# State-space mixer, gated attention and two gated feed-forward layers, forward pass

A Trainium2 kernel in Tile, and a series of changes to it. Each change is traced through the code, then its result is given.

`stream` walks one list of weight units: each is loaded on `nc.sync` into one of six `wraw` buffers, split on ScalarE and VectorE into a high and a low F32R part, and multiplied on TensorE into PSUM banks, `acc` banks for the wide units. Between the pieces, `Flow` advances generators from three first-in first-out queues, `urgent`, `mid` and `lazy`, which emit the normalisation, activation, transpose and residual work. `pair` replaces some row groups of two neighbouring blocks by seven products over quarter blocks, with partial results in four `mis` banks; in the gate and up products of the feed-forward layers two sums of weights per group are formed in DRAM by accumulating DMAs. Under `tc.manual_schedule()` each engine issues its instructions in the order in which the code writes them; beyond that, instructions are ordered by the data dependencies of their tiles and by the slots of each tag: four for `tok`, four `mis` banks, fifteen for `slot`.

## The inputs

The reference program's inputs, by name, type and shape:

~~~text
x: float32 [1, 256, 2048]
a_norm_w: float32 [1, 2048]
a_in_proj: float32 [1, 2048, 10304]
a_conv_w: float32 [1, 4, 6144]
a_conv_b: float32 [1, 6144]
a_dt_bias: float32 [1, 64]
a_A_log: float32 [1, 64]
a_D: float32 [1, 64]
a_gnorm_w: float32 [1, 4096]
a_out_proj: float32 [1, 4096, 2048]
kv_norm_w: float32 [2048]
w_kvf: float32 [2048, 4112]
b_f: float32 [16]
k_norm_w: float32 [128]
b_norm_w: float32 [1, 2048]
w_q: float32 [1, 2048, 2048]
q_norm_w: float32 [1, 128]
w_o: float32 [1, 2048, 2048]
ffn_norm_w: float32 [2, 2048]
w_gate_up: float32 [2, 2048, 11264]
w_down: float32 [2, 5632, 2048]
~~~

## The kernel

This version passes the check below. Parts that the changes do not touch are left out, as marked.

~~~python
from collections import deque
from contextlib import ExitStack
import concourse.bass as bass
import concourse.tile as tile
from concourse import mybir
from concourse.masks import make_identity, make_upper_triangular
from concourse._compat import with_exitstack
F32 = mybir.dt.float32
F32R = mybir.dt.float32r
AF = mybir.ActivationFunctionType
ALU = mybir.AluOpType
AX = mybir.AxisListType
PSUM = bass.MemoryType.PSUM
DRAM = bass.MemoryType.DRAM
P = 128
T = 256
NT = T // P
DM = 2048
KD = DM // P
NB = 512
DI = 4096
G = 8
NH = 64
HPG = NH // G
HD = 64
DFF = 5632
NFB = DFF // NB
AH = 16
EPS = 1e-6
SCALE = 128.0 ** -0.5
BIG = 1e30
KT = 4
WOUT, DN0, DN1 = (4, 6), (3, 7), (3, 6, 9)
WARM = 9
RAW = 6
SPL = 4
PACE = 8
LAT = 0.4
STEP = 1.3
AHEAD = (4.0, 4.0, 4.0)
C_AN, C_F0, C_KV, C_BN, C_F1 = 0, 16, 32, 48, 64
C_GN = 80
C_QW, C_KW = 112, 113
C_CW = 114
NCOLS = C_CW + 48 * 5
R_DTB, R_AL, R_D, R_BF = 0, 64, 128, 192
NROWS = 208
class Do(tuple):
    def __add__(self, other):
        return Do(tuple(self) + tuple(other))
def E(us):
    return Do((("E", us, None),))
def V(us):
    return Do((("V", us, None),))
def A(us, table=None):
    return Do((("A", us, table),))
def Q(us):
    return Do((("Q", us, None),))
EXP, SILU = "exp", "silu"
SYNC = object()
EVAC = object()
class Task:
    def __init__(self, gen, queue, ready=0.0):
        self.gen, self.queue, self.ready = gen, queue, ready
        self.done, self.evac, self.sync, self.on, self.last = False, False, False, None, "E"
class Flow:
    def __init__(self):
        self.urgent, self.mid, self.lazy = deque(), deque(), deque()
        self.at = {"E": 0.0, "A": 0.0, "V": 0.0, "Q": 0.0}
        self.table, self.current = None, None
    def spawn(self, gen, queue=None):
        q = self.urgent if queue is None else queue
        t = Task(gen, q, max(self.at["E"], self.current.ready if self.current else 0.0))
        q.append(t)
        return t
    def work(self, eng, us, ready=0.0, table=None):
        if table is not None and table != self.table:
            self.table = table
            us += 1.3
        self.at[eng] = max(self.at[eng], ready) + us
        return self.at[eng]
# ... lines 82 to 99 left out
    def waits(self, t):
        if t.on is not None and t.on.done:
            t.ready = max(t.ready, t.on.ready)
            t.on = None
        return t.on is not None
    def pump(self):
        for q, ahead in ((self.urgent, AHEAD[0]), (self.mid, AHEAD[1]), (self.lazy, AHEAD[2])):
            while q:
                t = q[0]
                now = self.at["E"]
                if t.done:
                    q.popleft()
                elif self.waits(t) or t.ready > now + (-LAT if t.sync else ahead):
                    break
                elif max(self.at["A"], self.at["V"]) > now + ahead:
                    return
                else:
                    self.advance(t)
    def finish_all(self, lazy=True):
        for q in (self.urgent, self.mid, self.lazy) if lazy else (self.urgent, self.mid):
            while q:
                self.finish(q[-1])
                q.popleft()
    def finish(self, t, evac=False):
        while not (t.evac if evac else t.done):
            first = t.queue[0]
            if first.done:
                t.queue.popleft()
            elif self.waits(first):
                self.finish(first.on)
            else:
                self.advance(first)
class Slot:
    def __init__(self, summed=False):
        self.tile, self.task, self.summed, self.sums, self.adder = None, None, summed, None, None
class Unit:
    def __init__(self, blk, kg, src, width, ks, step=2):
        self.blk, self.kg, self.src, self.width, self.ks = blk, kg, src, width, ks
        self.pieces = [list(range(a, min(a + step, len(ks)))) for a in range(0, len(ks), step)]
        self.raw, self.dead = None, False
class Sum:
    def __init__(self, one, other):
        self.one, self.other, self.tile, self.made = one, other, None, False
class Block:
    def __init__(self, xs, done, fills=None, wcol=None):
        self.xs, self.done, self.fills, self.wcol = xs, done, fills, wcol
        self.units, self.ps, self.task, self.after = [], None, None, None
class Cross:
    def __init__(self, left, right, parts, made):
        self.left, self.right, self.parts, self.made, self.ps = left, right, parts, made, {}
        self.order = "fdcaegb" if made else "dgacebf"
class Group:
    def __init__(self, cross, units, x, first, last):
        self.cross, self.units, self.x, self.first, self.last = cross, units, x, first, last
@with_exitstack
def kernel_body(ctx: ExitStack, tc: tile.TileContext, xT_d, x_d, cols_d, rows_d, wdt_d, win_d,
# ... lines 156 to 158 left out
    const = ctx.enter_context(tc.tile_pool(name="const", bufs=1))
    slots = ctx.enter_context(tc.tile_pool(name="slots", bufs=15))
    wraw = ctx.enter_context(tc.tile_pool(name="wraw", bufs=RAW))
    wspl = ctx.enter_context(tc.tile_pool(name="wspl", bufs=SPL))
    work = ctx.enter_context(tc.tile_pool(name="work", bufs=4))
    phase = ctx.enter_context(tc.tile_pool(name="phase", bufs=1))
    small = ctx.enter_context(tc.tile_pool(name="small", bufs=4))
    acc = ctx.enter_context(tc.tile_pool(name="acc", bufs=4, space=PSUM))
    mis = ctx.enter_context(tc.tile_pool(name="mis", bufs=4, space=PSUM))
    dram = ctx.enter_context(tc.tile_pool(name="dram", bufs=1, space=DRAM))
    uid = [0]
    def nm(s):
        uid[0] += 1
        return f"{s}_{uid[0]}"
    def slot(shape, dtype=F32, name="sl"):
        return slots.tile(shape, dtype, tag="slot", name=nm(name))
    def bank(shape):
        return mis.tile(shape, F32, tag="mis", name=nm("mis"))
    def tok(name):
        return work.tile([P, NB], F32, tag="tok", name=nm(name))
    def tiny(width, name):
        return small.tile([P, width], F32, tag=f"{name}{width}", name=nm(name))
    flow = Flow()
    spawn = flow.spawn
    def split_hi(hi, src, scal=None):
        if scal is None:
            nc.scalar.copy(out=hi, in_=src)
        else:
            nc.scalar.activation(hi, src, AF.Copy, scale=scal)
    def split_lo(hi, lo, src, scal=None):
        if scal is None:
            nc.vector.tensor_tensor(out=lo, in0=src, in1=hi.bitcast(F32), op=ALU.subtract)
        else:
            nc.vector.scalar_tensor_tensor(out=lo, in0=src, scalar=scal, in1=hi.bitcast(F32),
                                           op0=ALU.mult, op1=ALU.subtract)
    def split(hi, lo, src, scal=None):
        split_hi(hi, src, scal)
        split_lo(hi, lo, src, scal)
    cols = const.tile([P, NCOLS], F32, name="cols")
    rows = const.tile([P, NROWS], F32, name="rows")
    nc.sync.dma_start(out=cols, in_=cols_d)
    table = const.tile([P, 8], F32, name="table")
    nc.vector.memset(table, 0.0)
    nc.scalar.copy(out=table, in_=table)
    ident = const.tile([P, P], F32, name="ident")
    make_identity(nc, ident)
    triu = const.tile([P, P], F32, name="triu")
    make_upper_triangular(nc, triu)
    ones = const.tile([P, P], F32, name="ones")
    nc.gpsimd.memset(ones, 1.0)
    mhalf = const.tile([P, 4], F32, name="mhalf")
    nc.gpsimd.memset(mhalf, -0.5)
    amask = const.tile([P, 2, P], F32, name="amask")
# ... lines 212 to 214 left out
    h = const.tile([P, NT, DM], F32, name="h")
    def col(i):
        return cols[:, i:i + 1]
    blocks = []
    sums = []
    def halves(b, kg, src, ks):
        w = src.rearrange("p (k n) -> p k n", n=NB)
        return [Unit(b, kg, w[:, 2 * i:2 * i + 2], NB, ks[i]) for i in range(2)]
    def wide(xs, src, done, fills=None, wcol=None):
        b = Block(xs, done, fills, wcol)
        for kg in range(len(xs)):
            b.units += halves(b, kg, src[kg], ([0, 1], [2, 3]))
        blocks.append(b)
    def narrow(xs, src, width, done, wcol=None):
        b = Block(xs, done, None, wcol)
        b.units.append(Unit(b, 0, src, width, list(range(KT * len(xs))), NB // width))
        blocks.append(b)
    def pair(xs, sources, done, fills, crossed, parts, made=False):
        both = [Block(xs, d, f) for d, f in zip(done, fills)]
        x = Cross(*both, parts, made)
        order, rights = [], []
        for kg in range(len(xs)):
            us = [halves(b, kg, src[kg], ([0, 2], [1, 3])) for b, src in zip(both, sources)]
            if kg in crossed:
                if not (made and kg > crossed[0]):
                    order += rights
                    rights = []
                (b11, b21), (b12, b22) = us
                if made:
                    c, a = Sum(b22.src, b12.src), Sum(b22.src, b21.src)
                    sums.extend((c, a))
                    first = {"f": b12, "d": b21, "c": Unit(None, kg, c, NB, [1, 3]),
                             "a": Unit(None, kg, a, NB, [1, 3]), "g": b11}
                else:
                    first = {"d": b21, "g": b11, "+": b22, "f": b12}
                order.append(Group(x, first, xs[kg], kg == crossed[0], kg == crossed[-1]))
            else:
                for b, u in zip(both, us):
                    b.units += u
                order += us[0]
                rights += us[1]
        if made and len(crossed) > 1:
            n = next(i for i in range(len(order) - 1, 0, -1) if isinstance(order[i], Group))
            both[0].after = order.pop(n)
            order.append(both[0].after)
        blocks.append(order + rights)
    def next_sum(n=1):
        for _ in range(n):
            i = next((i for i, v in enumerate(sums) if not v.made), None)
            if i is None:
                return
            for v in sums[i:i + 2]:
                if v.tile is None:
                    v.tile = dram.tile([P, 2, NB], F32, name=nm("wsum"))
                    nc.gpsimd.dma_start(out=v.tile, in_=v.one)
            nc.gpsimd.dma_start(out=sums[i].tile, in_=sums[i].other, accum_op=ALU.add)
            sums[i].made = True
    def slot_of(s):
        t = None
        while t is not s.task:
            t = s.task
            flow.finish(t)
        return s.tile
    def load(u, apart=False, before=None):
        u.raw = wraw.tile([P, len(u.ks), u.width], F32, tag="wraw", name=nm("wraw"))
        src = u.src
        if isinstance(src, Sum):
            while not src.made:
                next_sum()
            src = src.tile
        for js in u.pieces if apart else [range(len(u.ks))]:
            if before is not None:
                before([u.ks[j] for j in js])
            nc.sync.dma_start(out=u.raw[:, js[0]:js[-1] + 1, :], in_=src[:, js[0]:js[-1] + 1, :])
    def split_piece(u, js):
        n = len(js)
        us = n * u.width / 1024
        ready = flow.work("V", 1.14 * us, flow.work("A", 0.95 * us, flow.at["E"]) + LAT)
        raw = u.raw[:, js[0]:js[0] + n, :]
        wcol = u.blk.wcol
        u.dead = js is u.pieces[-1]
        if u.width < NB:
            both = wspl.tile([P, n, 2, u.width], F32R, tag="whi", name=nm("whi"))
            if wcol is not None:
                nc.vector.tensor_tensor(out=raw, in0=raw, op=ALU.mult,
                                        in1=cols[:, wcol + js[0]:wcol + js[0] + n].unsqueeze(2).to_broadcast([P, n, u.width]))
            split(both[:, :, 0, :], both[:, :, 1, :], raw)
            return both, None, ready
        hi = wspl.tile([P, n, u.width], F32R, tag="whi", name=nm("whi"))
        lo = wspl.tile([P, n, u.width], F32R, tag="wlo", name=nm("wlo"))
        if wcol is None:
            split(hi, lo, raw)
        else:
            for i, j in enumerate(js):
                split(hi[:, i, :], lo[:, i, :], raw[:, i, :], col(wcol + u.kg * KT + u.ks[j]))
        return hi, lo, ready
    def split_cross(group, name):
        us = group.units
        def add(out, in0, in1):
            flow.work("V", 1.22, flow.at["E"])
            nc.vector.tensor_tensor(out=us[out].raw, in0=us[in0].raw, in1=us[in1].raw, op=ALU.add)
        if group.cross.made:
            place, dead = {"e": "c", "b": "c"}, {"f": "f", "c": "d", "a": "a", "g": "g", "b": "c"}
# ... lines 318 to 323 left out
        hi = wspl.tile([P, 2, NB], F32R, tag="whi", name=nm("whi"))
        lo = wspl.tile([P, 2, NB], F32R, tag="wlo", name=nm("wlo"))
# ... lines 326 to 335 left out
    def cross_step(group, name, parts):
# ... lines 337 to 343 left out
        if group.first:
            if name == "d":
                flow.finish_all(False)
            x.ps[name] = own[name] if name in own else bank([P, NB])
        ps = x.ps[name]
        def a_of(part, p):
            if name in "dgb":
                k, t = {"d": (1, 0), "g": (0, 0), "b": (0, 1)}[name]
                return s[:, part, 2 * p + k, t * P:(t + 1) * P]
            return act.sums[:, "acef".index(name), part, p, :]
        for p in range(2):
            xh, xl = a_of(0, p), a_of(1, p)
            nc.tensor.matmul(ps, lhsT=xh, rhs=hi[:, p, :], start=group.first and p == 0 and name not in own, stop=False)
            nc.tensor.matmul(ps, lhsT=xh, rhs=lo[:, p, :], start=False, stop=False)
            stop = name in "gb" and x.left.after is group if name in own else group.last
            nc.tensor.matmul(ps, lhsT=xl, rhs=hi[:, p, :], start=False, stop=stop and p == 1)
        if group.last and name == "e":
            spawn(x.parts(x))
        if name == "b" and x.left.after is group:
            finish_block(x.left)
        flow.work("E", STEP)
        flow.pump()
    def finish_block(b):
        b.task = spawn(b.done(b.ps))
        if b.fills is not None:
            b.fills.task = b.task
    def stream(pre_load, pre_split):
        pieces, units = [], []
        for b in blocks:
            for u in b.units if isinstance(b, Block) else b:
                if isinstance(u, Group):
                    pieces += [(u, n) for n in u.cross.order]
                    units += u.units.values()
                else:
                    pieces += [(u, ks) for ks in u.pieces]
                    units.append(u)
        parts = {}
        loaded, dead = [0], [0]
        def load_on():
            while dead[0] < len(units) and units[dead[0]].dead:
                dead[0] += 1
            while loaded[0] < min(dead[0] + RAW, len(units)):
                i = loaded[0]
                if i in pre_load:
                    pre_load[i]()
                if i % PACE == PACE - 1:
                    next_sum()
                load(units[i], i == 0, load_x0 if i < 2 else None)
                loaded[0] += 1
        def split_to(n):
            for i in range(len(parts), min(n, len(pieces))):
                u, js = pieces[i]
                if i in pre_split:
                    pre_split[i]()
                parts[i] = split_cross(u, js) if isinstance(u, Group) else split_piece(u, js)
                load_on()
        load_on()
        split_to(SPL - 1)
        held = deque()
        for i, (u, ks) in enumerate(pieces):
            split_to(i + SPL)
            if isinstance(u, Group):
                cross_step(u, ks, parts[i])
                continue
            b = u.blk
            nk = KT * len(b.xs)
            hi, lo, ready = parts[i]
            flow.work("E", 0.0, ready)
            if u.width < NB:
                if b.ps is None:
                    b.ps = bank([2 * u.width, T])
                for j, k in enumerate(u.ks[n] for n in ks):
                    both = hi[:, j].rearrange("p a n -> p (a n)")
                    s = slot_of(b.xs[k // KT])
                    nc.tensor.matmul(b.ps, lhsT=both, rhs=s[:, 0, k % KT, :], start=k == 0, stop=False)
                    nc.tensor.matmul(b.ps, lhsT=both, rhs=s[:, 1, k % KT, :], start=False, stop=k == nk - 1)
                flow.work("E", 0.22 * len(ks))
                if ks is u.pieces[-1]:
                    b.task = spawn(b.done(b.ps))
                continue
            if b.ps is None:
                held.append(b)
                if len(held) > 2:
                    flow.finish(held.popleft().task, evac=True)
                b.ps = [acc.tile([P, u.width], F32, tag="acc", name=nm("acc")) for _ in range(NT)]
            last = b.after is None and u is b.units[-1] and ks is u.pieces[-1]
            order = [(j, t) for j in range(len(ks)) for t in range(NT)]
            if last:
                order = [(j, t) for t in range(NT) for j in range(len(ks))]
            for n, (j, t) in enumerate(order):
                k = u.kg * KT + u.ks[ks[j]]
                s = slot_of(b.xs[k // KT])
# ... lines 436 to 447 left out
    def rsqrt_of(ss, n, width):
        ms = tiny(width, "ms")
        nc.vector.tensor_scalar(out=ms, in0=ss, scalar1=1.0 / n, scalar2=EPS, op0=ALU.mult, op1=ALU.add)
        r = tiny(width, "rs")
        nc.gpsimd.tensor_tensor(out=r, in0=ms, in1=mhalf[:, :width], op=ALU.pow)
        return r
    def sumsq(src, out1):
        nc.scalar.activation(tok("junk"), src, AF.Square, accum_out=out1)
    def to_slot(dst, src, wcol):
        s = dst.tile = slot([P, 2, KT, T], F32R, "xT")
        for half in range(2):
# ... lines 459 to 474 left out
            if dst.summed:
                yield from sums_of(dst, half, ps, wcol)
    def sums_of(dst, half, ps, wcol):
        y = tok("y").rearrange("p (f t) -> p f t", t=T)
        for f in range(2):
            nc.scalar.activation(y[:, f], ps[:, f, :], AF.Copy, scale=col(wcol + 2 * half + f))
        yield A(0.9)
        yield from sums_from(dst, half, y)
    def sums_from(dst, half, y):
        if half == 0:
            dst.sums = slot([P, 4, 2, 2, P], F32R, "xS")
        s = tok("xsum").rearrange("p (n t) -> p n t", t=P)
        sub = ALU.subtract
        nc.vector.tensor_tensor(out=s[:, 0], in0=y[:, 1, P:], in1=y[:, 0, P:], op=sub)
        nc.vector.tensor_tensor(out=s[:, 1], in0=y[:, 1, :P], in1=y[:, 1, P:], op=sub)
        nc.vector.tensor_tensor(out=s[:, 2], in0=y[:, 1, :P], in1=s[:, 0], op=sub)
        nc.vector.tensor_tensor(out=s[:, 3], in0=y[:, 0, :P], in1=s[:, 2], op=sub)
        yield V(0.9)
        split(dst.sums[:, :, 0, half, :], dst.sums[:, :, 1, half, :], s)
        yield A(0.6) + V(0.6)
    def add_sums(dst):
        def run():
            if not dst.task.done:
                yield dst.task
            s = dst.tile
            for half in range(2):
                y = tok("y").rearrange("p (f t) -> p f t", t=T)
                part = [s[:, i, 2 * half:2 * half + 2, :].bitcast(F32) for i in range(2)]
                nc.vector.tensor_tensor(out=y, in0=part[0], in1=part[1], op=ALU.add)
                yield V(0.66)
                yield from sums_from(dst, half, y)
        dst.adder = spawn(run(), flow.lazy)
    def h_slot(dst, j, wcol):
        yield from to_slot(dst, lambda t, f: h[:, t, (4 * j + f) * P:(4 * j + f + 1) * P],
                           None if wcol is None else wcol + 4 * j)
    def softplus(v, n):
        tmp = tok("sp")
# ... lines 512 to 514 left out
        yield V(0.15) + A(0.15, EXP)
        nc.vector.tensor_scalar(out=av, in0=u, scalar1=2.0, scalar2=None, op0=ALU.add)
        nc.vector.reciprocal(out=av, in_=av)
        nc.vector.tensor_tensor(out=z, in0=u, in1=av, op=ALU.mult)
# ... lines 519 to 523 left out
        for k in range(m - 1, 0, -1):
            nc.vector.scalar_tensor_tensor(out=q, in0=q, scalar=1.0 / (2 * k + 1), in1=z2, op0=ALU.add, op1=ALU.mult)
            if k % 3 == 0:
                yield V(0.6)
        nc.vector.scalar_tensor_tensor(out=q, in0=q, scalar=1.0, in1=z, op0=ALU.add, op1=ALU.mult)
        nc.vector.tensor_scalar(out=v, in0=v, scalar1=0.0, scalar2=None, op0=ALU.max)
        nc.vector.scalar_tensor_tensor(out=v, in0=q, scalar=2.0, in1=v, op0=ALU.mult, op1=ALU.add)
        yield V(0.6)
    def of_h(j):
        return [[h[:, t, i * NB:(i + 1) * NB] for t in range(NT)] for i in (j, j + 1)]
    def tt(out, in0, in1, op=ALU.add):
        nc.vector.tensor_tensor(out=out, in0=in0, in1=in1, op=op)
        return V(0.66)
    def parts_to_h(j):
        def run(x):
            m, ((l0, l1), (r0, r1)), sub = x.ps, of_h(j), ALU.subtract
            v, w = tok("d"), tok("w")
            nc.scalar.copy(out=v, in_=m["d"])
            yield A(0.48)
            yield tt(l0, l0, v)
            yield tt(v, m["e"], v, sub)
            yield tt(w, m["a"], v)
            yield tt(v, m["c"], v, sub)
            yield tt(r0, r0, w)
            yield tt(w, w, m["c"], sub)
            yield tt(l1, l1, v)
            yield tt(r1, r1, w)
        return run
    def out_stage(xs, w_d, wcol, crossed, summed=()):
        ss = const.tile([P, NT, 4], F32, name=nm("ss"))
        nxt = [Slot(j in summed) for j in range(4)]
        r = [None]
        def done(j):
            def run(ps):
                for t in range(NT):
                    hb = h[:, t, j * NB:(j + 1) * NB]
                    yield tt(hb, hb, ps[t])
                yield EVAC
                nxt[j].task = spawn(take(j), flow.mid)
            return run
        def take(j):
            yield SYNC
            yield from h_slot(nxt[j], j, wcol)
            for t in range(NT):
                sumsq(h[:, t, j * NB:(j + 1) * NB], ss[:, t, j:j + 1])
                yield A(0.6)
            if j == 3:
                tot = tiny(NT, "tot")
                nc.vector.tensor_reduce(out=tot, in_=ss, axis=AX.X, op=ALU.add)
                r[0] = rsqrt_of(tot, DM, NT)
        for j in (0, 2):
            pair(xs, w_d[j:j + 2], (done(j), done(j + 1)), nxt[j:j + 2], crossed, parts_to_h(j))
        return nxt, r
    def ffn_up(xs, r, gu_d, summed):
        acts = [Slot() for _ in range(NFB)]
        sub = ALU.subtract
        def parts(x):
            m = x.ps
            d, v, y, u = (tok(i) for i in ("d", "v", "y", "u"))
            x.part = d, y, v, u
            nc.scalar.copy(out=d, in_=m["d"])
            yield A(0.48)
            yield tt(v, m["e"], d, sub)
            yield tt(y, m["c"], v, sub)
            yield tt(v, m["a"], v)
            yield tt(u, v, m["c"], sub)
        def gate(x, ps):
            for t, g in enumerate(x.part[:2]):
                yield tt(g, ps[t], g)
            yield EVAC
            for t, g in enumerate(x.part[:2]):
                nc.scalar.activation(g, g, AF.Silu, scale=r[0][:, t:t + 1])
                yield A(0.6, SILU)
        def up(x, ps, nb):
            g, s = x.part[:2], x.part[2:]
            for t in range(NT):
                yield tt(s[t], ps[t], s[t])
            yield EVAC
            for t in range(NT):
                nc.vector.scalar_tensor_tensor(out=s[t], in0=s[t], scalar=r[0][:, t:t + 1], in1=g[t], op0=ALU.mult, op1=ALU.mult)
                yield V(0.66)
            yield SYNC
            yield from to_slot(acts[nb], lambda t, f: s[t][:, f * P:(f + 1) * P], None)
            if nb == NFB - 1:
                for kg in summed:
                    add_sums(acts[kg])
        for nb in range(NFB):
            x = [None]
            def took(y, x=x):
                x[0] = y
                return parts(y)
            pair(xs, gu_d[2 * nb:2 * nb + 2], (lambda ps, x=x: gate(x[0], ps), lambda ps, x=x, nb=nb: up(x[0], ps, nb)),
                 (None, acts[nb]), (1, 2) if nb < NFB - 1 else (2,), took, made=True)
        return acts
    ssm = phase.tile([P, 8, NH], F32, tag="c2", name="ssm")
    dt, a_t, acum = ssm[:, 0:2, :], ssm[:, 2:4, :], ssm[:, 4:6, :]
    aneg, ea = ssm[:, 6, :], ssm[:, 7, :]
    acT_d = dram.tile([NH, T], F32, name="acT_d")
    rstd = const.tile([P, NT], F32, name="rstd")
    xs1 = [Slot() for _ in range(4)]
    xraw = [None] * 4
    def load_x(kg):
        if kg % 2 == 0:
            xraw[kg] = slot([P, 2, KT, T], F32, "xraw")
            xraw[kg + 1] = xraw[kg]
        if kg > 0:
            nc.sync.dma_start(out=xraw[kg][:, kg % 2], in_=xT_d[:, kg * KT:(kg + 1) * KT, :])
    def load_x0(ks):
        nc.sync.dma_start(out=xraw[0][:, 0, ks[0]:ks[-1] + 1], in_=xT_d[:, ks[0]:ks[-1] + 1, :])
    def split_x(kg):
        def run():
            s = xs1[kg].tile = slot([P, 2, KT, T], F32R, "xT")
            for k in range(KT):
                split(s[:, 0, k, :], s[:, 1, k, :], xraw[kg][:, kg % 2, k, :], col(C_AN + kg * KT + k))
                yield A(0.4) + V(0.4)
        xs1[kg].task = spawn(run())
        return xs1[kg].task
    def stats():
# ... lines 642 to 646 left out
        for a in range(2):
            nc.vector.tensor_reduce(out=red[:, a], in_=sq[a].rearrange("p g k t -> p t (g k)"), axis=AX.X, op=ALU.add)
            yield V(2.2)
        yield SYNC
# ... lines 651 to 655 left out
        ms = tiny(NT, "ms")
        nc.vector.tensor_scalar(out=ms, in0=ps[:, :, 0], scalar1=1.0 / DM, scalar2=EPS, op0=ALU.mult, op1=ALU.add)
        nc.gpsimd.tensor_tensor(out=rstd, in0=ms, in1=mhalf[:, :NT], op=ALU.pow)
        yield E(0.5) + V(0.1) + Q(0.96)
    def late_loads():
        nc.sync.dma_start(out=rows, in_=rows_d.partition_broadcast(P))
    x_v = x_d.rearrange("(t p) d -> p t d", p=P)
    def dt_done(psT):
        ps = yield from turn(psT, NH)
        for t in range(NT):
            for part, add in ((0, rows[:, R_DTB:R_DTB + NH]), (1, dt[:, t])):
                nc.vector.scalar_tensor_tensor(out=dt[:, t], in0=ps[:, t, part], scalar=rstd[:, t:t + 1],
                                               in1=add, op0=ALU.mult, op1=ALU.add)
        spawn(decay(), flow.mid)
        yield V(0.3)
    def turn(psT, n):
        raw = tok("nar")
        nc.scalar.copy(out=raw[:2 * n, :T], in_=psT)
        yield A(0.3)
        yield EVAC
        yield SYNC
        ps = bank([P, NT, 2, n])
        for t in range(NT):
            nc.tensor.transpose(ps[:, t].rearrange("p a n -> p (a n)"), raw[:2 * n, t * P:(t + 1) * P],
                                ident[:2 * n, :2 * n])
        yield E(0.2)
        return ps
# ... lines 683 to 736 left out
    btok = phase.tile([P, G, P], F32, tag="c4", name="btok")
    def bc_done(i):
        def run(ps):
            if i % 2 == 0:
                bc[i // 2] = slot([P, G, T], F32, "bc")
            dst = bc[i // 2][:, 4 * (i % 2):4 * (i % 2) + 4, :]
            yield stat[0]
            yield from conv_block(ps, 32 + 4 * i, dst)
            if i < 2:
                spawn(to_btok(i, dst), flow.mid)
        return run
    def to_btok(i, dst):
        yield SYNC
        pb = bank([P, 4, P])
        for f in range(4):
            nc.tensor.transpose(pb[:, f, :], dst[:, f, 0:P], ident)
        yield E(0.43)
        nc.scalar.copy(out=btok[:, 4 * i:4 * i + 4, :], in_=pb)
        yield A(0.5)
    xs_pair = [None] * 4
    def xs_of(g):
        return xs_pair[g // 2][:, g % 2]
    ssd_task = [None] * G
    def x_done(g):
        def run(ps):
            if g % 2 == 0:
                xs_pair[g // 2] = slot([P, 2, NT, NB], F32, "xs")
            xf = slot([P, 4, T], F32, "xf")
            yield from conv_block(ps, 4 * g, xf)
            spawn(x_back(g, xf), flow.mid)
        return run
    def x_back(g, xf):
        xg = xs_of(g)
        yield SYNC
        for t in range(NT):
            pt = bank([P, 4, P])
            for f in range(4):
                nc.tensor.transpose(pt[:, f, :], xf[:, f, t * P:(t + 1) * P], ident)
            yield E(0.43)
            nc.scalar.copy(out=xg[:, t], in_=pt.rearrange("p f q -> p (f q)"))
            yield A(0.5)
        ssd_task[g] = spawn(ssd(g), flow.lazy)
    def by_head(ap):
        return ap.rearrange("p (h d) -> p h d", d=HD)
    def per_head(ap):
        return ap.unsqueeze(2).to_broadcast([P, HPG, HD])
    def ssd(g):
# ... lines 784 to 802 left out
        cbm = phase.tile([P, NT, P], F32, tag="c15", name=nm("cbm"), bufs=4)
# ... lines 804 to 846 left out
    def z_done(g):
        def run(ps):
            if g >= 2:
                yield ys[g - 2].task
            zs = []
            for t in range(NT):
                z = tok("zs")
                nc.scalar.activation(z, ps[t], AF.Silu, scale=rstd[:, t:t + 1])
                zs.append(z)
                yield A(0.57, SILU)
            ys[g].task = spawn(gate_y(g, zs), flow.mid)
            if g == G - 1:
                for kg in WOUT:
                    add_sums(ys[kg])
        return run
    def gate_y(g, zs):
        yield ssd_task[g if g < 5 else G - 1]
        xg = xs_of(g)
        ssg = tiny(NT, "ssg")
# ... lines 866 to 868 left out
        for t in range(NT):
            nc.scalar.activation(zs[t], xg[:, t], AF.Square, accum_out=ssg[:, t:t + 1])
            yield A(0.6)
        rg = rsqrt_of(ssg, NB, NT)
        yield V(0.08) + Q(0.96)
        for t in range(NT):
            nc.scalar.activation(xg[:, t], xg[:, t], AF.Copy, scale=rg[:, t:t + 1])
            yield A(0.6)
        yield SYNC
        yield from to_slot(ys[g], lambda t, f: xg[:, t, f * P:(f + 1) * P], C_GN + 4 * g)
    def load_h():
        for t in range(NT):
            nc.sync.dma_start(out=h[:, t], in_=x_v[:, t])
    for i in range(2):
        wide(xs1, win_d[i], bc_done(i))
    narrow(xs1, wdt_d, NH, dt_done)
    for i in range(2, 4):
        wide(xs1, win_d[i], bc_done(i))
    for g in range(G):
        wide(xs1, win_d[4 + g], x_done(g))
    for g in range(G):
        wide(xs1, win_d[12 + g], z_done(g))
    xs2, r2 = out_stage(ys, wout_d, C_F0, WOUT, summed=(1, 2))
    act0 = ffn_up(xs2, r2, gu0_d, DN0)
    xsq, r3 = out_stage(act0, dn0_d, None, DN0)
    qT, kT, cub, oT = [None] * 2, [None] * 2, [None] * 2, [Slot() for _ in range(4)]
    at = {}
    def qk_done(j, wc, dst):
        def run(ps):
            if dst is qT and j == 0:
                r3sq = at["r3sq"] = phase.tile([P, NT], F32, tag="r3sq", name="r3sq")
                nc.vector.tensor_tensor(out=r3sq, in0=r3[0], in1=r3[0], op=ALU.mult)
                at["r3"] = phase.tile([P, NT], F32, tag="r3", name="r3")
                nc.vector.tensor_copy(out=at["r3"], in_=r3[0])
            if j % 2 == 0:
                dst[j // 2] = slot([P, 8, T], F32, "qkT")
            rr, r3sq = at["r3"], at["r3sq"]
            sqs = []
            for t in range(NT):
                sq = tok("sq")
                nc.scalar.activation(sq, ps[t], AF.Square)
                sqs.append(sq)
                yield A(0.48)
            rs = []
            for t in range(NT):
                s4 = tiny(4, "s")
                nc.vector.tensor_reduce(out=s4, in_=sqs[t].rearrange("p (h d) -> p h d", d=P), axis=AX.X, op=ALU.add)
                nc.vector.tensor_scalar(out=s4, in0=s4, scalar1=r3sq[:, t:t + 1], scalar2=None, op0=ALU.mult)
                rs.append(rsqrt_of(s4, P, 4))
                yield V(0.85) + Q(0.96)
            for t in range(NT):
                nc.vector.tensor_scalar(out=rs[t], in0=rs[t], scalar1=rr[:, t:t + 1], scalar2=None, op0=ALU.mult)
                nc.vector.tensor_tensor(out=sqs[t].rearrange("p (h d) -> p h d", d=P),
                                        in0=ps[t].rearrange("p (h d) -> p h d", d=P),
                                        in1=rs[t].unsqueeze(2).to_broadcast([P, 4, P]), op=ALU.mult)
                yield V(0.75)
            yield EVAC
            yield SYNC
            for t in range(NT):
                pt = bank([P, 4, P])
                for f in range(4):
                    nc.tensor.transpose(pt[:, f, :], sqs[t][:, f * P:(f + 1) * P], ident)
                yield E(0.43)
                nc.scalar.activation(dst[j // 2][:, 4 * (j % 2):4 * (j % 2) + 4, t * P:(t + 1) * P], pt, AF.Copy,
                                     scale=col(wc))
                yield A(0.57)
            if dst is kT:
                at["k", j].done, at["k", j].ready = True, flow.current.ready
            if dst is kT and j == 0:
                for i in (0, 2):
                    at["sm", i] = spawn(softmax(i), flow.lazy)
        return run
    def f_done(psT):
        ps = yield from turn(psT, AH)
        lf = phase.tile([P, NT, AH], F32, tag="lf", name="lf")
        cum = at["cum"] = phase.tile([P, NT, AH], F32, tag="cum", name="cum")
        for t in range(NT):
            for part, add in ((0, rows[:, R_BF:R_BF + AH]), (1, lf[:, t])):
                nc.vector.scalar_tensor_tensor(out=lf[:, t], in0=ps[:, t, part], scalar=at["r3"][:, t:t + 1],
                                               in1=add, op0=ALU.mult, op1=ALU.add)
        spawn(gates(lf, cum), flow.mid)
        yield V(0.2)
    def gates(lf, cum):
# ... lines 952 to 968 left out
        cuT_d = dram.tile([AH, T], F32, name="cuT_d")
# ... lines 970 to 974 left out
    PARTS = ((0, slice(0, P)), (1, slice(P, 3 * P)))
    def softmax(h0):
# ... lines 977 to 979 left out
        if h0 == 0:
            at["cm"] = phase.tile([P, 2, 3 * P], F32, tag="c4", name="cm")
# ... lines 982 to 1012 left out
        for hh in heads:
# ... lines 1014 to 1017 left out
            at["pT", hh] = phase.tile([P, 3, P], F32, tag="c15", name=nm("pT"), bufs=4)
            nc.scalar.copy(out=at["pT", hh], in_=pp[hh])
            yield A(0.37)
    def v_done(j):
        def run(ps):
            v = slot([P, NT, NB], F32, "v")
            for t in range(NT):
                nc.scalar.activation(v[:, t], ps[t], AF.Copy, scale=at["r3"][:, t:t + 1])
                yield A(0.57)
            oT[j].task = spawn(values(j, v), flow.mid)
            if j == 2:
                add_sums(oT[j])
        return run
    def values(j, v):
        s = oT[j].tile = slot([P, 2, KT, T], F32R, "oT")
        yield SYNC
        for i in range(4):
# ... lines 1035 to 1039 left out
            vs = [v[:, t, i * P:(i + 1) * P] for t in range(NT)]
            nc.tensor.matmul(po[:, 0:P], lhsT=vs[0], rhs=pT[:, 0, :], start=True, stop=True)
            nc.tensor.matmul(po[:, P:T], lhsT=vs[0], rhs=pT[:, 1, :], start=True, stop=False)
            nc.tensor.matmul(po[:, P:T], lhsT=vs[1], rhs=pT[:, 2, :], start=False, stop=True)
            if hh % 2 == 1 and hh + 3 < AH:
                at["sm", hh + 3] = spawn(softmax(hh + 3), flow.lazy)
            yield E(0.64)
            split(s[:, 0, i, :], s[:, 1, i, :], po)
            yield A(0.4) + V(0.4)
    for j in range(4):
        at["k", j] = Task(None, None)
    for j in range(4):
        wide(xsq, wq_d[j], qk_done(j, C_QW, qT), wcol=C_BN)
    narrow(xsq, wf_d, AH, f_done, C_KV)
    for kind, j in ("k0", "v0", "k1", "v1", "k2", "k3", "v2", "v3"):
        j = int(j)
        if kind == "k":
            wide(xsq, wk_d[j], qk_done(j, C_KW, kT), wcol=C_KV)
        else:
            wide(xsq, wv_d[j], v_done(j), wcol=C_KV)
    xs4, r4 = out_stage(oT, wo_d, C_F1, (2,), summed=(1, 2))
    act1 = ffn_up(xs4, r4, gu1_d, DN1)
    out_v = out_d.rearrange("(t p) d -> p t d", p=P)
    def final(j):
        def run(ps):
            cs = slice(j * NB, (j + 1) * NB)
            for t in range(NT):
                nc.vector.tensor_tensor(out=h[:, t, cs], in0=h[:, t, cs], in1=ps[t], op=ALU.add)
                nc.sync.dma_start(out=out_v[:, t, cs], in_=h[:, t, cs])
                yield V(0.6)
        return run
    for j in (0, 2):
        pair(act1, dn1_d[j:j + 2], (final(j), final(j + 1)), (None, None), DN1, parts_to_h(j))
    pre_load = {2 * i: (lambda i=i: load_x(i)) for i in range(4)}
    pre_load[10] = late_loads
    pre_load[24] = load_h
    pre_split = {0: lambda: flow.advance(split_x(0)), 1: lambda: flow.advance(xs1[0].task),
                 2: lambda: flow.finish(xs1[0].task)}
    for i in range(1, 4):
        pre_split[2 * i + 1] = lambda i=i: flow.finish(split_x(i))
    pre_split[8] = lambda: stat.append(spawn(stats()))
    blocks[0].units[0].pieces = [[0], [1]]
    warm = bank([P, P])
    for _ in range(WARM):
        nc.tensor.matmul(warm, lhsT=ident, rhs=ident, start=True, stop=True)
    stream(pre_load, pre_split)
PAIRED = (0, 2, 1, 3)
def _blocks(w, order=(0, 1, 2, 3)):
    import numpy as np
    k, n = w.shape
    w = w.reshape(k // 512, KT, P, n // NB, NB)[:, order]
    return np.ascontiguousarray(w.transpose(3, 0, 2, 1, 4)).reshape(n // NB, k // 512, P, KT * NB)
def _narrow(w):
    import numpy as np
    k, n = w.shape
    return np.ascontiguousarray(w.reshape(k // P, P, n).transpose(1, 0, 2))
def _cols(v):
    return v.reshape(-1, P).T
# ... lines 1098 to 1109 left out
    def gu(w):
        g, u = _blocks(w[:, :DFF], PAIRED), _blocks(w[:, DFF:], PAIRED)
        return np.stack([g, u], axis=1).reshape(2 * NFB, 4, P, KT * NB)
# ... lines 1113 to 1131 left out
def kernel(**inputs):
# ... lines 1133 to 1139 left out
    for name, a in _layout(inputs).items():
        a = _np.ascontiguousarray(a)
        arrays[f"in_{name}_dram"] = a
        args.append(nc.dram_tensor(f"in_{name}_dram", a.shape, _mybir.dt.from_np(a.dtype), kind="ExternalInput").ap())
    args.append(nc.dram_tensor("out_0_dram", (T, DM), _mybir.dt.float32, kind="ExternalOutput").ap())
# ... lines 1145 to 1149 left out
~~~

## The check

Each version is built for the chip and then run in the instruction-level simulator with its race detector on. The run must end, and the outputs must be finite and agree with the reference within bounds. A version can fail by a data race (a PSUM bank conflict among them), a semaphore race, a deadlock, NaN or inf, wrong values, a read of memory that it has not written, or a refusal by the build. The simulator fills memory that was never written with NaN and refuses most reads of bytes that still belong to an earlier tile. Tile gives a tile its slot at its first write; tiles of one tag take their slots in the order in which the code first writes them, while other ready work may be reordered; a deadlock over slots is found when the kernel is built.

## Change 1, to the kernel above

~~~diff
--- before.py
+++ after.py
@@ -34,7 +34,7 @@
 WARM = 9
 RAW = 6
 SPL = 4
-PACE = 8
+PACE = (224, 6, 12)
 LAT = 0.4
 STEP = 1.3
 AHEAD = (4.0, 4.0, 4.0)
@@ -258,17 +258,15 @@
             both[0].after = order.pop(n)
             order.append(both[0].after)
         blocks.append(order + rights)
-    def next_sum(n=1):
-        for _ in range(n):
-            i = next((i for i, v in enumerate(sums) if not v.made), None)
-            if i is None:
-                return
-            for v in sums[i:i + 2]:
-                if v.tile is None:
-                    v.tile = dram.tile([P, 2, NB], F32, name=nm("wsum"))
-                    nc.gpsimd.dma_start(out=v.tile, in_=v.one)
-            nc.gpsimd.dma_start(out=sums[i].tile, in_=sums[i].other, accum_op=ALU.add)
-            sums[i].made = True
+    def next_sum():
+        new = next((v for v in sums if v.tile is None), None)
+        old = next((v for v in sums if v.tile is not None and not v.made), None)
+        if new is not None:
+            new.tile = dram.tile([P, 2, NB], F32, name=nm("wsum"))
+            nc.sync.dma_start(out=new.tile, in_=new.one)
+        if old is not None:
+            nc.gpsimd.dma_start(out=old.tile, in_=old.other, accum_op=ALU.add)
+            old.made = True
     def slot_of(s):
         t = None
         while t is not s.task:
@@ -386,7 +384,8 @@
                 i = loaded[0]
                 if i in pre_load:
                     pre_load[i]()
-                if i % PACE == PACE - 1:
+                pace = PACE[1] if i < PACE[0] else PACE[2]
+                if i % pace == pace - 1:
                     next_sum()
                 load(units[i], i == 0, load_x0 if i < 2 else None)
                 loaded[0] += 1
@@ -549,7 +548,7 @@
             yield tt(l1, l1, v)
             yield tt(r1, r1, w)
         return run
-    def out_stage(xs, w_d, wcol, crossed, summed=()):
+    def out_stage(xs, w_d, wcol, crossed, summed=(), later=()):
         ss = const.tile([P, NT, 4], F32, name=nm("ss"))
         nxt = [Slot(j in summed) for j in range(4)]
         r = [None]
@@ -571,6 +570,8 @@
                 tot = tiny(NT, "tot")
                 nc.vector.tensor_reduce(out=tot, in_=ss, axis=AX.X, op=ALU.add)
                 r[0] = rsqrt_of(tot, DM, NT)
+                for kg in later:
+                    add_sums(nxt[kg])
         for j in (0, 2):
             pair(xs, w_d[j:j + 2], (done(j), done(j + 1)), nxt[j:j + 2], crossed, parts_to_h(j))
         return nxt, r
@@ -585,12 +586,15 @@
             yield A(0.48)
             yield tt(v, m["e"], d, sub)
             yield tt(y, m["c"], v, sub)
+        def parts_of_up(x):
+            m, v, u = x.ps, *x.part[2:]
             yield tt(v, m["a"], v)
             yield tt(u, v, m["c"], sub)
         def gate(x, ps):
             for t, g in enumerate(x.part[:2]):
                 yield tt(g, ps[t], g)
             yield EVAC
+            yield from parts_of_up(x)
             for t, g in enumerate(x.part[:2]):
                 nc.scalar.activation(g, g, AF.Silu, scale=r[0][:, t:t + 1])
                 yield A(0.6, SILU)
@@ -613,7 +617,7 @@
                 x[0] = y
                 return parts(y)
             pair(xs, gu_d[2 * nb:2 * nb + 2], (lambda ps, x=x: gate(x[0], ps), lambda ps, x=x, nb=nb: up(x[0], ps, nb)),
-                 (None, acts[nb]), (1, 2) if nb < NFB - 1 else (2,), took, made=True)
+                 (None, acts[nb]), (1, 2) if 0 < nb < NFB - 1 else (2,), took, made=True)
         return acts
     ssm = phase.tile([P, 8, NH], F32, tag="c2", name="ssm")
     dt, a_t, acum = ssm[:, 0:2, :], ssm[:, 2:4, :], ssm[:, 4:6, :]
~~~

The change makes `next_sum` copy one `Sum` through `nc.sync` and accumulate an earlier one per call, paces it by `PACE = (224, 6, 12)`, moves the last two instructions of `parts` into `gate`, and crosses only group 2 at `nb == 0`. Two things are to be checked: whether the `mis` banks `a` and `c` and the `tok` slots free without a cycle, and whether each `wsum` is complete before `load` reads it.

At `e`, `spawn(x.parts(x))` puts `parts` in `urgent`; `gate` and `up` join behind it, and only the head of a queue advances. `parts` writes `d`, `v`, `y` from banks `d`, `e`, `c`. After `yield EVAC`, `gate` completes `v` and writes `u` from banks `a` and `c`; `up` reads both later. These are four `tok` tiles for four slots, and `acts` are made by `Slot()`, so `sums_of` asks for none. The next pair opens its `d` bank after `flow.finish_all(False)`, with `gate` and `up` traced to their ends. Each slot waits on earlier code only.

`next_sum` picks `old` before it assigns `new.tile`, so a `Sum` is copied in one call and accumulated in the next. `load` repeats the call until `src.made`, then reads `src.tile`. Copy, accumulate and load name one `wsum` tile, so the accumulate and the load each get a wait on the DMA in front. The Trainium skill's page "DMA: Bandwidth & Descriptors" names that completion semaphore as the ordering between DMAs, and accumulation stays on `nc.gpsimd`, as the page requires.

Verdict: it passes the check.

Result: the version passed the check.

## Change 2, on top of change 1

~~~diff
--- before.py
+++ after.py
@@ -34,7 +34,7 @@
 WARM = 9
 RAW = 6
 SPL = 4
-PACE = (224, 6, 12)
+PACE = 8
 LAT = 0.4
 STEP = 1.3
 AHEAD = (4.0, 4.0, 4.0)
@@ -384,8 +384,7 @@
                 i = loaded[0]
                 if i in pre_load:
                     pre_load[i]()
-                pace = PACE[1] if i < PACE[0] else PACE[2]
-                if i % pace == pace - 1:
+                if i % PACE == PACE - 1:
                     next_sum()
                 load(units[i], i == 0, load_x0 if i < 2 else None)
                 loaded[0] += 1
@@ -548,7 +547,7 @@
             yield tt(l1, l1, v)
             yield tt(r1, r1, w)
         return run
-    def out_stage(xs, w_d, wcol, crossed, summed=(), later=()):
+    def out_stage(xs, w_d, wcol, crossed, summed=()):
         ss = const.tile([P, NT, 4], F32, name=nm("ss"))
         nxt = [Slot(j in summed) for j in range(4)]
         r = [None]
@@ -570,8 +569,6 @@
                 tot = tiny(NT, "tot")
                 nc.vector.tensor_reduce(out=tot, in_=ss, axis=AX.X, op=ALU.add)
                 r[0] = rsqrt_of(tot, DM, NT)
-                for kg in later:
-                    add_sums(nxt[kg])
         for j in (0, 2):
             pair(xs, w_d[j:j + 2], (done(j), done(j + 1)), nxt[j:j + 2], crossed, parts_to_h(j))
         return nxt, r
@@ -586,15 +583,12 @@
             yield A(0.48)
             yield tt(v, m["e"], d, sub)
             yield tt(y, m["c"], v, sub)
-        def parts_of_up(x):
-            m, v, u = x.ps, *x.part[2:]
             yield tt(v, m["a"], v)
             yield tt(u, v, m["c"], sub)
         def gate(x, ps):
             for t, g in enumerate(x.part[:2]):
                 yield tt(g, ps[t], g)
             yield EVAC
-            yield from parts_of_up(x)
             for t, g in enumerate(x.part[:2]):
                 nc.scalar.activation(g, g, AF.Silu, scale=r[0][:, t:t + 1])
                 yield A(0.6, SILU)
@@ -617,7 +611,7 @@
                 x[0] = y
                 return parts(y)
             pair(xs, gu_d[2 * nb:2 * nb + 2], (lambda ps, x=x: gate(x[0], ps), lambda ps, x=x, nb=nb: up(x[0], ps, nb)),
-                 (None, acts[nb]), (1, 2) if 0 < nb < NFB - 1 else (2,), took, made=True)
+                 (None, acts[nb]), (1, 2) if nb < NFB - 1 else (2,), took, made=True)
         return acts
     ssm = phase.tile([P, 8, NH], F32, tag="c2", name="ssm")
     dt, a_t, acum = ssm[:, 0:2, :], ssm[:, 2:4, :], ssm[:, 4:6, :]
~~~

The change restores `PACE = 8`, the undivided `parts`, the old `out_stage` signature and the crossing of groups 1 and 2 at `nb == 0`, keeping the one-copy, one-accumulate `next_sum`. Two things are to be checked: whether the loop in `load` ends with the needed `Sum` made, and whether each accumulate into `wsum` follows the `nc.sync` copy that fills it and precedes the load that reads it.

With `made=True`, `pair` appends two `Sum` objects per crossed group. Ten pairs cross groups 1 and 2 and the last crosses one, so each feed-forward layer has 21 groups and 42 sums, 84 in all. Counting sums from 0, call k + 1 of `next_sum` copies sum k. `old` is chosen before `new.tile` is assigned, so call k + 2 accumulates sum k and sets `made`. Once no `new` is left, a call still accumulates the remaining `old`. Call 85 makes the last one, so `while not src.made` ends for every `Sum`.

The copy into `new.tile` is on `nc.sync`, the accumulate on `nc.gpsimd`, and the load on `nc.sync` again. All three name one DRAM tile, emitted in that order. By the Trainium skill's page "DMA: Bandwidth & Descriptors" the queues give no such order; only a completion semaphore does. The accumulate writes what the copy wrote and the load reads what the accumulate wrote, so both get a wait derived from the tile's accesses.

The undivided `parts` writes `v` and `u` in full before `gate` and `up`, which stand behind it in `urgent`.

Verdict: it passes the check.

Result: the version passed the check.

## Change 3, to the kernel above

~~~diff
--- before.py
+++ after.py
@@ -585,6 +585,8 @@
             yield A(0.48)
             yield tt(v, m["e"], d, sub)
             yield tt(y, m["c"], v, sub)
+        def parts_of_up(x):
+            m, v, u = x.ps, *x.part[2:]
             yield tt(v, m["a"], v)
             yield tt(u, v, m["c"], sub)
         def gate(x, ps):
~~~

The change puts the last two subtractions and additions of `parts`, those on `m["a"]` and on `u`, under a new generator `parts_of_up`. Two things are to be checked: whether `v` and `u` hold their full values before `up` reads them through `x.part[2:]`, and whether the `mis` banks `a` and `c` get every read they need before their slots pass on.

`x.part` is `d, y, v, u`, so `up` takes `v` and `u` from `x.part[2:]`. `parts` writes `d`, then `v` as `m["e"]` less `d`, then `y`, and ends. The two lines that came next are now in the body of `parts_of_up`, which only its `def` line names. Neither `parts`, `gate` nor `up` calls it, so it emits no instruction; of the four tiles `gate` touches `d` and `y` alone.

At `nb == 0`, `up` runs `yield tt(s[t], ps[t], s[t])`. With `t == 0` it adds to a `v` that lacks `m["a"]`, a finite wrong value that only the final comparison could show. With `t == 1` the tile is `u`: this instruction is its first write, which gives it a `tok` slot, and it also reads `u` as `in1`. Those bytes belong to an earlier `tok` tile: the last four written before `parts` are the `junk` tiles of `take(2)` and `take(3)`. The read is refused here.

Bank `a` takes six matmuls from each of two groups and is never read; `c` is read once, for `y`. On a chip, stale squares would enter `acts[0]`.

Verdict: it reads memory that it has not written, or goes out of bounds.

Result: the version read memory that it had not written, or went out of bounds.

~~~text
RuntimeError: Attempt to read data for sbuf tensor u_1143_6254 (id: 952) accessed memory that's potentially conflicting with
  - junk_1095_6071 (line 178, id: 910)
~~~

## Change 4, on top of change 1

~~~diff
--- before.py
+++ after.py
@@ -615,6 +615,8 @@
             x = [None]
             def took(y, x=x):
                 x[0] = y
+                if xs[1].adder is not None:
+                    flow.finish(xs[1].adder)
                 return parts(y)
             pair(xs, gu_d[2 * nb:2 * nb + 2], (lambda ps, x=x: gate(x[0], ps), lambda ps, x=x, nb=nb: up(x[0], ps, nb)),
                  (None, acts[nb]), (1, 2) if 0 < nb < NFB - 1 else (2,), took, made=True)
@@ -892,7 +894,7 @@
         wide(xs1, win_d[4 + g], x_done(g))
     for g in range(G):
         wide(xs1, win_d[12 + g], z_done(g))
-    xs2, r2 = out_stage(ys, wout_d, C_F0, WOUT, summed=(1, 2))
+    xs2, r2 = out_stage(ys, wout_d, C_F0, WOUT, summed=(2,), later=(1,))
     act0 = ffn_up(xs2, r2, gu0_d, DN0)
     xsq, r3 = out_stage(act0, dn0_d, None, DN0)
     qT, kT, cub, oT = [None] * 2, [None] * 2, [None] * 2, [Slot() for _ in range(4)]
@@ -1061,7 +1063,7 @@
             wide(xsq, wk_d[j], qk_done(j, C_KW, kT), wcol=C_KV)
         else:
             wide(xsq, wv_d[j], v_done(j), wcol=C_KV)
-    xs4, r4 = out_stage(oT, wo_d, C_F1, (2,), summed=(1, 2))
+    xs4, r4 = out_stage(oT, wo_d, C_F1, (2,), summed=(2,), later=(1,))
     act1 = ffn_up(xs4, r4, gu1_d, DN1)
     out_v = out_d.rearrange("(t p) d -> p t d", p=P)
     def final(j):
~~~

The change takes `xs[1].sums` out of `to_slot`, builds it through `add_sums` at the end of `take(3)`, and has `took` finish that adder before `parts` starts. Two things are to be checked: whether the adder's `tok` and `slot` tiles find slots without waiting on later code, and whether `xs[1].sums` is written before the `nb == 1` group at `kg` 1 reads it.

`take(3)` spawns the adder after `done(3)`, hence after every matmul on the previous stage's slots. By then four `xT` tiles and the `xS` of slot 2 are written, so the adder's `xS` is the sixth of 15. Four `xT`, two `xS` and nine `acts` fill the 15 in `up` at `nb == 8`; at `nb == 9` four `xT`, one `xS` and ten `acts` make 15, and the `xS` of slot 1 was last read by the `kg` 1 group of that pair, earlier in the code. In `tok`, the adder holds `y` and `xsum`, two tiles per half. `took` runs `flow.finish(xs[1].adder)` before `parts(y)` is queued, so `d`, `v`, `y` and then `u` find all four slots released by earlier code.

`flow.finish_all(False)` at `name == "d"` of the `nb == 0` group completes `take(3)`, so `adder` is set when `e` calls `took`. The finished adder has written both halves of `dst.sums`. At `nb == 0` the crossed tuple is `(2,)`, which leaves `kg` 1 as plain units. The `kg` 1 group of `nb == 1` stands after that pair in `blocks`, so it reads finished sums.

Verdict: it passes the check.

Result: the version passed the check.

## Change 5, on top of change 4

~~~diff
--- before.py
+++ after.py
@@ -594,7 +594,6 @@
             for t, g in enumerate(x.part[:2]):
                 yield tt(g, ps[t], g)
             yield EVAC
-            yield from parts_of_up(x)
             for t, g in enumerate(x.part[:2]):
                 nc.scalar.activation(g, g, AF.Silu, scale=r[0][:, t:t + 1])
                 yield A(0.6, SILU)
~~~

The change removes `yield from parts_of_up(x)` from `gate`, leaving the rest of `gate`, `parts` and `up` as they are. Two things are to be checked: whether both tiles of `x.part[2:]`, `v` and `u`, are written with their full sums before `up` reads them, and whether the products in the `mis` banks `a` and `c` reach the outputs that depend on them.

`took` sets `x[0]`, and `x.part` holds `d, y, v, u`. `parts` writes `d`, `v` as `m["e"]` less `d`, and `y`. The addition of `m["a"]` to `v` and the only write of `u` before `up` stand in `parts_of_up`, whose one caller was the removed line of `gate`. Its `def` remains, but no generator is made from it, so neither instruction is emitted.

Before `parts` at `nb == 0`, the adder writes four `tok` tiles: `y`, `xsum`, `y`, `xsum`. `d`, `v` and `y` then take three slots. `up` runs `yield tt(s[t], ps[t], s[t])`: at `t == 0` it uses a `v` without `m["a"]`, wrong but finite, a fault that waits for the comparison. At `t == 1` it reads `u` as `in1` in the instruction that first writes it. The slot it receives still carries the adder's last `xsum`, and the read of those bytes is refused.

Bank `a` gets six matmuls from the single group at `nb == 0` and no reader; `c` reaches only `y`. On a chip `acts[0]` would be built in part from stale sums.

Verdict: it reads memory that it has not written, or goes out of bounds.

Result: the version read memory that it had not written, or went out of bounds.

~~~text
RuntimeError: Attempt to read data for sbuf tensor u_1149_6281 (id: 951) accessed memory that's potentially conflicting with
  - xsum_1133_6217 (line 178, id: 935)
~~~
